# A change to a kernel

A Trainium2 kernel in raw Bass. Each change is traced through the code before it is run; then its result is given, and at the end why.

## The inputs

From the reference program:

~~~python
D_MODEL = 1024
BATCH = 1
SEQ = 512
DEPTH = 1
CHUNK = 64
D_MIX = D_MODEL
HEAD_DIM = 64
D_RWKV = D_MIX // 2
D_SB = D_MIX - D_RWKV
H_RWKV = D_RWKV // HEAD_DIM
H_SB = D_SB // HEAD_DIM
DECAY_LORA = 64
ICLR_LORA = 64
GATE_LORA = 128
VRES_LORA = 32
C_RWKV = 3 * D_RWKV + DECAY_LORA + ICLR_LORA + GATE_LORA
C_IN = C_RWKV + 3 * D_SB
SB_BLOCK = 128
N_EXPERTS = 32
TOP_K = 4
D_FF_EXPERT = D_MODEL
SWIGLU_ALPHA = 1.702
SWIGLU_LIMIT = 7.0
MOE_BLOCK = 128
NORM_EPS = 1e-6
GN_EPS = 1e-5 * HEAD_DIM
L2_EPS = 1e-12
CONV_WIDTH_A = D_MODEL // 2
CONV_K = 3
N_HEADS = 8
N_KV_GROUPS = 2
HEADS_PER_GROUP = N_HEADS // N_KV_GROUPS
ATTN_WIDTH = N_HEADS * HEAD_DIM
KV_WIDTH = N_KV_GROUPS * HEAD_DIM
CMP_BLOCK = 32
CMP_STRIDE = 16
SEL_BLOCK = 64
N_SEL = 16
WINDOW = 512
Q_BLOCK = 128
N_NSA_BRANCH = 3
ROPE_THETA = 10000.0
D_FF = 2816
N_MERGE = 2
EPS = 1e-6
NEG = -1e30
FORCE = 1e9
IN_COLS = sum(SPLIT_SIZES)
_drawn_inputs = setup_inputs
def setup_inputs(seed=0):
    out = dict(first_inputs(seed))
    for name, value in second_inputs(seed + 1).items():
        if name != "x":
            out[name + "_2"] = value
    return out
def setup_inputs(seed=0):
    import zlib
    import numpy as np
    out = dict(_drawn_inputs(seed))
    spreads = {}
    factors = {'norm1_g': 4.444,
     'decay_up': 2.854,
     'iclr_a0': 3.349,
     'k_k': 15.176,
     'lnx_w': 29.619,
     'lnx_b': 28.436,
     'q_norm_g': 6.024,
     'k_norm_g': 8.0,
     'sb_out_g': 18.217,
     'router_b': 15.018,
     'exp_b1': 8.0,
     'exp_b2': 25.41,
     'norm1_g_2': 3.165,
     'q_norm_g_2': 34.812,
     'k_norm_g_2': 34.208,
     'cmp_k_pe_2': 23.743,
     'cmp_v_pe_2': 33.072,
     'norm2_g_2': 15.36,
     'ffn_conv_b_2': 22.551,
     'norm2_g': 4.672}
    for name, (base, spread) in spreads.items():
        noise = np.random.default_rng([zlib.crc32(name.encode()), seed]).standard_normal(out[name].shape)
        drawn = base * np.exp(spread * noise) if base else spread * noise
        out[name] = jnp.asarray(drawn.astype(out[name].dtype))
    for name, factor in factors.items():
        out[name] = (out[name] * factor).astype(out[name].dtype)
    return out
~~~

## The kernel

This version passes the check below. Parts that the changes do not touch are left out, as marked.

~~~python
from contextlib import ExitStack
import numpy as np
import concourse.bass as bass
from concourse import mybir
ALU = mybir.AluOpType
ACT = mybir.ActivationFunctionType
AX = mybir.AxisListType
F32 = mybir.dt.float32
I32 = mybir.dt.int32
U32 = mybir.dt.uint32
BF16 = mybir.dt.bfloat16
P = 128
T = 512
D = 1024
KD = D // P
# ... lines 16 to 19 left out
TOP_K = 4
# ... lines 21 to 24 left out
KF = FF2 // P
# ... lines 26 to 36 left out
MAX_CHUNK = 4096
SLOTS = 6
# ... lines 39 to 52 left out
    at, out = 0, {}
# ... lines 54 to 91 left out
    at = CONST_AT["eps"]
# ... lines 93 to 98 left out
class Plan:
    def __init__(self, keys, fixed):
        self.at = {k: i for i, k in enumerate(keys)}
# ... lines 102 to 110 left out
    def bank(self, key):
        return self.banks[key]
    def turn(self, key):
        return self.turns[key]
# ... lines 115 to 122 left out
    return order
A_B, A_C, A_X, Q2, KC, KV2, G_NSA, G_MERGE = 0, 512, 1024, 1536, 2048, 2304, 2816, 2840
def second_chunks():
    out = [("q2", ("q2", 3)), ("kv2", ("kv2", 3)), ("kc", ("g2", 3)), ("ac", ("ac", 3)), (("mg", 0), ("mg", 3, 0)), (("mg", 1), ("mg", 7, 0)),
# ... lines 127 to 135 stand in the diff
    return 4 if p % 8 == 0 else 2
def loop_fills():
    ends, total = [], 0
    for key in LOOP_FILLS:
        total += 4 if key[0] == "mg" else KD
        ends.append(total)
# ... lines 142 to 147 left out
WIN_CUTS = [0, 512, 1024, 1536, 1792, 2304, 2816, 3328]
WIN_TILES = [range(0, 4), range(4, 8), range(8, 12), range(12, 14), range(14, 18), range(18, 22)]
WIN_LAST = [("z", t[-1]) for t in WIN_TILES] + [("v", NT - 1)]
def program(nc, a, out):
# ... lines 152 to 154 left out
    keys = [("z", m) for m in range(22)] + [("v", t) for t in range(NT)]
# ... lines 156 to 165 left out
    for j in range(2):
        keys += [("mg", 4 + 2 * j, 0), ("mg", 5 + 2 * j, 0)] + [(n, t) for n in ("qkT", "kkT") for t in (2 * j, 2 * j + 1)]
    keys += [("cs", 0, 0), ("cs", 0, 1)]
    for t, key in enumerate([("ac", 2), ("ac", 3), ("ax", 0), ("ax", 1)]):
        keys += [key] + [("cs", t + 1, g) for g in range(2) if t < NT - 1] + [("cT", t, i) for i in range(2)]
    keys += [("ax", 2)] + LOOP_FILLS
    keys += [("ybT", t) for t in range(NT - 1)] + [("mg", 0, 1), ("ybT", NT - 1), ("mg", 1, 1)]
    for m in range(KD):
        keys += [("mg", m, 3)] + [("mg", m + 2, 1)] * (m + 2 < KD)
    fixed = {key: 6 + i % 2 for i, key in enumerate([("ac", 2), ("ac", 3), ("ax", 0), ("ax", 1), ("ax", 2)] + LOOP_FILLS)}
    fixed.update({("ybT", t): 2 + t for t in range(NT)})
# ... lines 177 to 183 stand in the diff
    fixed.update({("wo", m): 2 + m % 6 for m in range(KD)})
    plan = Plan(keys, fixed)
    fills_done = loop_fills()
    with ExitStack() as ctx:
        def sb(name, shape, dt=F32):
            return ctx.enter_context(nc.sbuf_tensor(name, shape, dt))
        def sem(name):
            return ctx.enter_context(nc.semaphore(name))
        ring = sb("ring", [P, SLOTS * MAX_CHUNK])
        xT = sb("xT", [P, KD, T])
        hT = sb("hT", [P, KD, T])
        cst = sb("cst", [P, CONST_N])
        vec = sb("vec", [P, VEC_N])
        arena = sb("arena", [P, 32 * T])
# ... lines 198 to 203 left out
        bank = [psum[:, i * T:(i + 1) * T] for i in range(8)]
# ... lines 205 to 209 left out
        def A(i, n=1):
            return arena[:, i * T:(i + n) * T]
        def R(i, n=1):
            return ring[:, i * T:(i + n) * T]
# ... lines 214 to 217 left out
        cst_in, vec_in, x_in, up_in = (sem(n) for n in ("cst_in", "vec_in", "x_in", "up_in"))
        slot_in = [sem(f"slot_in{s}") for s in range(SLOTS)]
        wo_in, rw_in = sem("wo_in"), sem("rw_in")
        ada_used = sem("ada_used")
        evac = [sem(f"evac{i}") for i in range(8)]
        filled = sem("filled")
        sq_ready, ss_done, rs_ready, h_ready = (sem(n) for n in ("sq_ready", "ss_done", "rs_ready", "h_ready"))
        sig_c, cond_ready, mod_mm, z_scaled = (sem(n) for n in ("sig_c", "cond_ready", "mod_mm", "z_scaled"))
        gates_lo, kk0_ready, kk2_ready, rk_ready, mid_ready, exp_ready = (sem(n) for n in (
            "gates_lo", "kk0_ready", "kk2_ready", "rk_ready", "mid_ready", "exp_ready"))
        prep_done = sem("prep_done")
        t1_mm, t1_sb, xn_mm, x_sb, xt_mm, xt_sb = (sem(n) for n in ("t1_mm", "t1_sb", "xn_mm", "x_sb", "xt_mm", "xt_sb"))
        inv_mm, inv_sb, am_mm, am_sb, y_sb, inverse_ready = (sem(n) for n in (
            "inv_mm", "inv_sb", "am_mm", "am_sb", "y_sb", "inverse_ready"))
        w_mm, w_sb, u_mm, u_sb, y_mm, s_mm, s_sb = (sem(n) for n in (
            "w_mm", "w_sb", "u_mm", "u_sb", "y_mm", "s_mm", "s_sb"))
        var_ready, std_ready, yn_ready = sem("var_ready"), sem("std_ready"), sem("yn_ready")
        mix_ready = sem("mix_ready")
        qk2_ready, qkn_ready = sem("qk2_ready"), sem("qkn_ready")
        l_mm, ln_ready, sp_ready, r_mm, r_masked, wt_ready, o_mm, o_sb = (sem(n) for n in (
            "l_mm", "ln_ready", "sp_ready", "r_mm", "r_masked", "wt_ready", "o_mm", "o_sb"))
        on_ready = sem("on_ready")
        dve_chain, act_chain = sem("dve_chain"), sem("act_chain")
        top_ready, eg_ready, route_ready, npass_ready = (sem(n) for n in (
            "top_ready", "eg_ready", "route_ready", "npass_ready"))
        w1_in = [sem(f"w1_in{k}") for k in range(KD)]
        w2_in = [sem(f"w2_in{q}") for q in range(QT4)]
        h2_out, rows_in, y_out, b2_in, idx_used, y_free = (sem(n) for n in ("h2_out", "rows_in", "y_out", "b2_in", "idx_used", "y_free"))
        b1_in, w1_free, w2_free = (sem(n) for n in ("b1_in", "w1_free", "w2_free"))
        oh_ready, idx_mm, idx_f, idx_sb, gx_mm, gx_sb, glu_ready, lin_ready, sig_ready, act_ready = (sem(n) for n in (
            "oh_ready", "idx_mm", "idx_f", "idx_sb", "gx_mm", "gx_sb", "glu_ready", "lin_ready", "sig_ready", "act_ready"))
        aT_mm, aT_sb, ye_sb = (sem(n) for n in ("aT_mm", "aT_sb", "ye_sb"))
        rows_ready, mix_mm, sum_ready, sum_chain, choice_chain, passed = (sem(n) for n in (
            "rows_ready", "mix_mm", "sum_ready", "sum_chain", "choice_chain", "passed"))
        yr_in = [sem(f"yr_in{t}") for t in range(NT)]
# ... lines 253 to 267 stand in the diff
        up_wa, up_g = A(26), A(27)
        acc = [A(28), A(29)]
        rstd = A(30)
        KR = R(16, 8).rearrange("p (c j t) -> p c j t", c=4, j=2)
        ktT = R(24, 4).rearrange("p (c t) -> p c t", c=4)
        btT = R(28, 4).rearrange("p (c t) -> p c t", c=4)
        bonus = R(32, 4).rearrange("p (c t) -> p c t", c=4)
        gT = R(36, 4).rearrange("p (c t) -> p c t", c=4)
        aT = R(40, 4).rearrange("p (c t) -> p c t", c=4)
        kkT = R(44, 4).rearrange("p (c t) -> p c t", c=4)
# ... lines 278 to 280 left out
        hflat = hT[:, :, :].rearrange("p k t -> p (k t)")
# ... lines 282 to 335 left out
        YR = [A(i, 2) for i in (14, 16, 18, 20, 0, 2, 4, 6, 8, 10, 12, 22, 24, 30, 14, 16)]
# ... lines 337 to 375 left out
        yb_tmp = A(9)
        crow = [A(28)[:, i * 256:i * 256 + 248] for i in range(2)]
        cPT = A(30, 2).rearrange("p (h q) -> p h q", h=NH)
        u_pos = sb("u_pos", [P, NT], I32)
# ... lines 380 to 385 stand in the diff
        csum = attn[:, 224:232]
        cmx = attn[:, 232:240]
        gs = attn[:, 240:248]
        cstat = attn[:, 250:254]
# ... lines 390 to 400 left out
            return 16 * t + 2 * (c + 4 * g) + j
        chunks2 = second_chunks()
        place2, total = {}, [16 * sum(v == s for v in slot_of.values()) for s in range(SLOTS)]
        last_in = {}
# ... lines 405 to 417 stand in the diff
            x, lo = ((0, 0), (1, 0), (2, 0), (1, 384))[kt]
            return bank[first + x][:, lo:lo + T - P * kt]
        def sb_logits(kt):
            return sb_part(2, kt)
# ... lines 422 to 424 left out
        def sb_e(h, kt):
            at = (h % 2) * 1280 + (0, 512, 896, 1152)[kt]
            return ring[:, at:at + T - P * kt]
# ... lines 428 to 430 left out
        wo_slot = lambda i: R(24 - 8 * i, 8).rearrange("p (k n) -> p k n", k=4)
        o_tok = R(8, 4).rearrange("p (t n) -> p t n", t=4)
# ... lines 433 to 436 left out
                out += [("am", k + 2, r) for r in range(4)] if k + 2 < NT else []
            return out
        def pieces_of(h):
            pieces = ["logits"] * (h + 1 < NH) + ["low", "high"] + ["values"] * (h > 0)
# ... lines 441 to 446 stand in the diff
        @block.sync
        def _(sp):
            sp.dma_start(cst[:, :], a["consts"]).then_inc(cst_in, 16)
            sp.dma_start(vec[:, :], a["vecs"]).then_inc(vec_in, 16)
            sp.dma_start(xT[:, :, :], a["xT"]).then_inc(x_in, 16)
# ... lines 452 to 457 left out
            for n, (kind, i) in enumerate(chunks):
# ... lines 459 to 465 left out
                lo, hi = (512 * i, 512 * i + 512) if kind == "ada" else (WIN_CUTS[i], WIN_CUTS[i + 1])
                src = (ada_w if kind == "ada" else w_in)[:, :, lo:hi]
                dst = ring[:, s * MAX_CHUNK:s * MAX_CHUNK + KD * (hi - lo)].rearrange("p (k n) -> p k n", k=KD)
                sp.dma_start(dst, src).then_inc(slot_in[s], 16)
# ... lines 470 to 510 left out
            w_fo = a["w_ffn_out_2"][0].rearrange("(k p) n -> p k n", p=P)
# ... lines 512 to 515 left out
            for name, _ in chunks2:
                if before[name]:
                    sp.wait_ge(filled, plan.at[before[name]] + 1)
                got = slot_in[place2[name][0]]
                if name == "q2":
                    sp.dma_start(slot2(name, KD, 512), w_in2[:, :, Q2:Q2 + 512]).then_inc(got, 16)
                elif name == "kv2":
                    sp.dma_start(slot2(name, KD, 512), w_in2[:, :, KV2:KV2 + 512]).then_inc(got, 16)
                elif name == "kc":
                    sp.dma_start(slot2(name, KD, 280)[:, :, 0:256], w_in2[:, :, KC:KC + 256]).then_inc(got, 16)
                    sp.dma_start(slot2(name, KD, 280)[:, :, 256:280], w_in2[:, :, G_NSA:G_NSA + 24]).then_inc(got, 16)
                elif name in ("ac", "ax", "ab"):
                    at = {"ac": A_C, "ax": A_X, "ab": A_B}[name]
                    sp.dma_start(slot2(name, KD, 512), w_in2[:, :, at:at + 512]).then_inc(got, 16)
                elif name in ("wa", "wb"):
                    sp.dma_start(slot2(name, 4, D), w_a if name == "wa" else w_b).then_inc(got, 16)
                elif name[0] == "mg":
                    at = G_MERGE + name[1] * 512
                    sp.dma_start(slot2(name, KD, 512), w_in2[:, :, at:at + 512]).then_inc(got, 16)
                elif name[0] == "w_o":
                    sp.dma_start(slot2(name, 4, D), w_o[:, 4 * name[1]:4 * name[1] + 4, :]).then_inc(got, 16)
                elif name[0] == "fi":
# ... lines 538 to 550 stand in the diff
            pool.sem_inc(idx_used, 1)
            pool.sem_inc(y_free, 1)
            pool.wait_ge(h2_out, 16)
            pool.wait_ge(npass_ready, 1)
# ... lines 555 to 562 left out
            def store(j, e):
                pool.wait_ge(ye_sb, j * EXPERTS + (e + 2))
                pool.sem_inc(pool_turn, 1)
                for q in range(QT4):
                    dst = y_rows[bass.ds(e, 1)][:, :, :, q * 256:(q + 1) * 256].rearrange("a s i n -> i (a s) n")
                    pool.dma_start(dst, Y[q * SG:(q + 1) * SG]).then_inc(y_out, 16)
# ... lines 569 to 588 left out
            pool.wait_ge(x2_ready, 1)
# ... lines 590 to 596 left out
        def _(act):
# ... lines 598 to 602 left out
            def take(key, *args, **kw):
                act.wait_ge(filled, plan.at[key] + 1)
                act.activation(args[0], bank[plan.bank(key)][:, :] if len(args) < 3 else args[2], args[1], **kw)\
                   .then_inc(evac[plan.bank(key)], 1)
            def squares(stage):
                for k in range(KD):
                    act.activation(hT[:, k, :], xT[:, k, :], ACT.Square).then_inc(sq_ready, 1)
            def root(stage):
                act.wait_ge(ss_done, stage + 1)
                act.activation(rstd, bank[4][:, :], ACT.Sqrt, scale=1.0 / D, bias=eps(0)).then_inc(rs_ready, 1)
# ... lines 613 to 795 left out
            for j in range(2):
                for m in (4 + 2 * j, 5 + 2 * j):
                    take(("mg", m, 0), mix2(m), ACT.Sigmoid)
                for t in (2 * j, 2 * j + 1):
                    b = plan.bank(("qkT", t))
                    act.wait_ge(filled, plan.at["qkT", t] + 1)
                    act.activation(QT[:, :, t * P:(t + 1) * P], bank[b][:, :].rearrange("p (c q) -> p c q", c=4), ACT.Copy).then_inc(evac[b], 1)
                for t in (2 * j, 2 * j + 1):
                    b = plan.bank(("kkT", t))
                    act.wait_ge(filled, plan.at["kkT", t] + 1)
                    act.activation(A(14, 2).rearrange("p (b n) -> p b n", b=2)[:, :, t * P:(t + 1) * P],
                                   bank[b][:, 0:256].rearrange("p (b n) -> p b n", b=2), ACT.Copy).then_inc(evac[b], 1)
# ... lines 808 to 810 left out
            def take_turned_weights(t):
                if t:
                    act.wait_ge(co_mm, t)
                for i in range(2):
                    b = plan.bank(("cT", t, i))
                    act.wait_ge(filled, plan.at["cT", t, i] + 1)
                    act.activation(cPT[0:N_CMP, 4 * i:4 * i + 4, :].rearrange("p h q -> p (h q)"), bank[b][0:N_CMP, :], ACT.Copy)\
                       .then_inc(evac[b], 1)
            def take_compressed(t):
                act.wait_ge(co_mm, t + 1)
                act.activation(yb_tok[:, t, :], bank[4 + t % 2][:, :], ACT.Copy).then_inc(co_sb, 1)
# ... lines 822 to 830 left out
            def turned(p):
                n = (p // 8 + 1) * P
                for g in range(2):
# ... lines 834 to 836 left out
                    act.activation(PTb[g][:, 0:n], bank[4 + g][:, 0:n], ACT.Copy).then_inc(pt_sb, 1)
# ... lines 838 to 854 left out
            def take_mixed(t):
                b = plan.bank(("ybT", t))
                act.wait_ge(filled, plan.at["ybT", t] + 1)
                act.activation(ybT[:, :, t * P:(t + 1) * P], bank[b][:, :].rearrange("p (c q) -> p c q", c=4), ACT.Copy).then_inc(evac[b], 1)
            for t in range(NT - 1):
                take_mixed(t)
            for m in range(KD):
                if m == 1:
                    take_mixed(NT - 1)
                if m >= 4:
                    act.wait_ge(mg_ready, m - 3)
                take(("mg", m, 1), gate2(m), ACT.Sigmoid)
            for k in range(KD):
# ... lines 868 to 881 stand in the diff
            def link(ins):
                chained[0] += 1
                ins.then_inc(dve_chain, 1)
                dve.wait_ge(dve_chain, chained[0])
            counts = {}
            def link_to(ins, signal, n=1):
                counts[signal.name] = counts.get(signal.name, 0) + n
                ins.then_inc(signal, n)
                dve.wait_ge(signal, counts[signal.name])
            def link_evac(ins, key):
                ins.then_inc(evac[plan.bank(key)], 1)
# ... lines 893 to 899 left out
            def conv(dst, src, w, bias, signal=None):
                if bias is None:
                    link(dve.tensor_scalar(dst, src, w[2], None, ALU.mult))
                else:
                    link(dve.tensor_scalar(dst, src, w[2], bias, ALU.mult, ALU.add))
                link(dve.scalar_tensor_tensor(out=dst[:, 1:T], in0=src[:, 0:T - 1], scalar=w[1], in1=dst[:, 1:T], op0=ALU.mult, op1=ALU.add))
                ins = dve.scalar_tensor_tensor(out=dst[:, 2:T], in0=src[:, 0:T - 2], scalar=w[0], in1=dst[:, 2:T], op0=ALU.mult, op1=ALU.add)
                if signal is None:
# ... lines 908 to 918 stand in the diff
                for k in range(KD):
                    dve.scalar_tensor_tensor(out=hT[:, k, :], in0=xT[:, k, :], scalar=col(name, k), in1=rstd,
                                             op0=ALU.mult, op1=ALU.mult).then_inc(h_ready, 1)
            def norm_scale(stage, scale, shift):
                dve.wait_ge(rs_ready, stage + 1)
                link(dve.reciprocal(rstd, rstd))
                for k in range(KD):
                    ins = dve.tensor_tensor(hT[:, k, :], xT[:, k, :], rstd, ALU.mult)
                link(ins)
                for k in range(KD):
                    dve.tensor_scalar(hT[:, k, :], hT[:, k, :], scale(k), shift(k), ALU.mult, ALU.add).then_inc(h_ready, 1)
# ... lines 930 to 951 left out
            def ada(n):
                s = slot_of["ada", n]
                dve.wait_ge(slot_in[s], 16 * load_of["ada", n])
# ... lines 955 to 974 left out
            for m in range(NZ):
                b = plan.bank(("z", m))
                dve.wait_ge(z_scaled, m + 1)
                dve.scalar_tensor_tensor(out=zs(m)[:, 1:T], in0=bank[b][:, 0:T - 1], scalar=col("shift_mu", m),
                                         in1=zs(m)[:, 1:T], op0=ALU.mult, op1=ALU.add).then_inc(evac[b], 1)
# ... lines 980 to 1276 left out
            with dve.Fori(0, passes) as j:
# ... lines 1278 to 1299 left out
                for t in range(NT):
                    dve.wait_ge(yr_in[t], j * (16 * TOP_K) + 16 * TOP_K)
                    total = YR[t * TOP_K]
# ... lines 1303 to 1361 left out
            for t in range(NT):
# ... lines 1363 to 1369 left out
                dst = q_tok[:, t, :].rearrange("p (c j d) -> p j c d", j=2, c=4)
# ... lines 1371 to 1449 left out
            for p in range(1, PAIRS):
# ... lines 1451 to 1453 left out
                for key in fills_done[p - 1]:
# ... lines 1455 to 1464 left out
                    else:
# ... lines 1466 to 1468 left out
                        dve.tensor_tensor(mix2(m), mix2(m), bank[b][:, :], ALU.mult).then_inc(evac[b], 1)
# ... lines 1470 to 1472 left out
            dve.tensor_tensor(mix2(KD - 1), mix2(KD - 1), bank[b][:, :], ALU.mult).then_inc(evac[b], 1)
            combine(NT - 1)
            for m in range(KD):
                b = plan.bank(("mg", m, 3))
                tile_evacuated(dve, ("mg", m, 1))
                dve.wait_ge(filled, plan.at["mg", m, 3] + 1)
# ... lines 1479 to 1500 stand in the diff
            def turn(key, parts, rows=P):
                b = plan.bank(key)
                pe.wait_ge(evac[b], plan.turn(key))
                for c, x in enumerate(parts):
                    ins = pe.transpose(bank[b][0:rows, c * P:(c + 1) * P], x, ident)
                ins.then_inc(filled, 1)
            def fill(key, parts, cols=T):
                b = plan.bank(key)
                if plan.turn(key):
                    pe.wait_ge(evac[b], plan.turn(key))
                dst = bank[b][:, 0:cols]
                for i, (l, r) in enumerate(parts):
                    ins = mm(dst, l, r, start=(i == 0), stop=(i == len(parts) - 1))
                ins.then_inc(filled, 1)
# ... lines 1515 to 1529 left out
            for i in range(7):
# ... lines 1531 to 1533 left out
                pe.wait_ge(slot_in[s], 16 * load_of["win", i])
                pe.wait_ge(h_ready, KD)
# ... lines 1536 to 1554 left out
            def head_sums(key, tiles, ready):
                b = plan.bank(key)
                if plan.turn(key):
                    pe.wait_ge(evac[b], plan.turn(key))
# ... lines 1559 to 1566 left out
            for c in range(4):
                mm(bank[4 + c][:, :], head_back[:, c * P:(c + 1) * P], kkr, start=True, stop=True).then_inc(filled, 1)
# ... lines 1569 to 1690 left out
            def logits(h, new, again):
# ... lines 1692 to 1701 left out
                for kt in (0, 1, 3, 2):
                    if new:
                        ins = mm(sb_logits(kt), k_sb[hp, c, kt * P:(kt + 1) * P], q_sb[hp, c, kt * P:T], start=(kt != 3), stop=True,
                                 skip_group_check=True)
                        if kt == 2:
                            ins.then_inc(l_mm, 1)
                    if again:
                        mm(sb_sums(kt), k_sb[gp, d, kt * P:(kt + 1) * P], q_sb[gp, d, kt * P:T], start=(kt != 3), stop=True,
                           skip_group_check=True)
            def sums(h, kts):
                pe.wait_ge(sp_ready, h * NT + NT)
                for kt in kts:
                    dst = sb_sums(kt)
# ... lines 1715 to 1837 left out
            def rows(j, e):
# ... lines 1839 to 1841 left out
                for k in range(KD):
                    if k % 2 == 0:
                        pe.wait_ge(w2_in[k // 2], it * 16 + 16)
                    for s in range(GROUPS):
                        for q in range(QT4):
                            ins = mm(bank[3 + s // 2][q * SG:(q + 1) * SG, (s % 2) * 256:(s % 2 + 1) * 256], aT2k[:, s, k % 2, k // 2, :],
                                     w2_slot(k)[:, q * 256:(q + 1) * 256], start=(k == 0 and s != 1), stop=(k == KD - 1),
                                     skip_group_check=True)
                            if s == GROUPS - 1:
                                ins.then_inc(w2_free, 1)
            with pe.Fori(0, passes) as j:
# ... lines 1853 to 1872 left out
                for t in range(NT):
                    pe.wait_ge(sum_ready, j * NT + (t + 1))
                    total = YR[t * TOP_K]
                    for m in range(KD):
                        ins = mm(bank[m][:, t * P:(t + 1) * P], total[:, m * P:(m + 1) * P], ident, start=False, stop=True,
                                 skip_group_check=True)
# ... lines 1879 to 2005 left out
            def loop_products():
                for key in LOOP_FILLS:
# ... lines 2008 to 2021 left out
                    pe.wait_ge(evac[b], plan.turn(key))
# ... lines 2023 to 2069 left out
            loaded2(pe, "wb")
            wb = slot2("wb", 4, D)
            for m in range(KD):
                fill(("mg", m, 3), [(wb[:, k, m * P:(m + 1) * P], ybT[:, k, :]) for k in range(4)])
                if m + 2 < KD:
                    merge_gate(m + 2, 1)
            for j in range(2):
                loaded2(pe, ("w_o", j))
            pe.wait_ge(mg_ready, KD)
# ... lines 2079 to 2102 stand in the diff
    def cols(x):
        return np.asarray(x).reshape(-1, P).T
    def twice(x):
        return np.concatenate([x, x], 0)
    i = inputs
    v = dict(c=cols(i["c"]), norm1_g=cols(i["norm1_g"]), norm2_g=cols(i["norm2_g"]), ada_b=cols(i["ada_b"]),
             shift_mu=cols(i["shift_mu"]), decay_w0=cols(i["decay_w0"]), iclr_a0=cols(i["iclr_a0"]), k_k=cols(i["k_k"]),
             k_a=cols(i["k_a"]), r_k=cols(i["r_k"]), lnx_w=cols(i["lnx_w"]), lnx_b=cols(i["lnx_b"]),
             sb_out_g=cols(i["sb_out_g"]), q_norm_g=twice(i["q_norm_g"].T), k_norm_g=twice(i["k_norm_g"].T),
# ... lines 2112 to 2117 left out
    arrays = dict(vecs=vecs, consts=constants(),
                  xT=np.ascontiguousarray(i["x"][0].T.reshape(KD, P, T).transpose(1, 0, 2)))
# ... lines 2120 to 2131 left out
~~~

## The check

Each version is built for the chip and then run in the instruction-level simulator with its race detector on. The run must end, and the outputs must be finite and agree with the reference within bounds. A version can fail by a data race, a semaphore race, a deadlock, NaN or inf, wrong values, a read of memory that it has not written, or a refusal by the build. The simulator fills memory that was never written with NaN and refuses most reads of bytes that still belong to an earlier tile.

## Change 1, to the kernel above

~~~diff
--- before.py
+++ after.py
@@ -127,9 +127,17 @@
            ("ax", ("ax", 3)), ("ab", ("ab", 3)), ("wa", ("mg", KD - 1, 2)), (("mg", 2), ("mg", 3, 1)), (("mg", 3), ("mg", 7, 1)),
            ("wb", ("mg", KD - 1, 3))]
     out += [(("w_o", j), ("w_o", KD - 1)) for j in range(2)]
-    out += [(("fi", j), ("gu", 2 * j + 1, 1)) for j in range(KF // 2)]
-    out += [(("fo", j), None) for j in range(6)]
+    out += [(("fi", j), ("gu", 2 * j + 1, 3)) for j in range(KF // 2)]
     return out
+def half_products(count):
+    out = [(0, 1), (1, 1), (0, 2), (1, 2), (0, 6), (0, 5), (0, 7), (1, 6), (0, 4), (0, 3), (1, 5), (1, 7)]
+    for m in range(2, count):
+        out += [(m, 1), (m - 1, 4), (m - 1, 3), (m, 2), (m, 6), (m, 5), (m, 7)]
+    return out + [(count - 1, 4), (count - 1, 3)]
+def down_loads():
+    before = [[("gu", KF - 5, 3)] * 2, [("gu", KF - 3, 3)] * 2, [("fd", 0, 7), ("fd", 0, 3)], [("fd", 1, 7), ("fd", 1, 3)]]
+    return [(("fo", q, i), before[q][i]) for q in range(KD // 2) for i in range(2)]
+HALF = T // 2
 PAIRS = 8 * NT
 LOOP_FILLS = [("ax", 3)] + [("ab", c) for c in range(4)] + [("mg", m, 2) for m in range(KD)]
 def loop_steps(p):
@@ -177,7 +185,10 @@
     fixed.update({("mg", m, 1): 6 + m % 2 for m in range(KD)})
     fixed.update({("mg", m, 3): 2 + m % 2 for m in range(KD)})
     keys += [("w_o", m) for m in range(KD)]
-    keys += [("gu", m, i) for m in range(KF) for i in range(2)]
+    for name, count in (("gu", KF), ("fd", KD // 2)):
+        keys += [(name, m, n) for m, n in half_products(count)]
+        for m in range(count):
+            fixed.update({(name, m, n): {2: 6, 3: 2, 5: 2}.get(n, 0) + m % 2 for n in range(1, 8)})
     fixed.update({("kkb", c): 4 + c for c in range(4)})
     for t in range(NT):
         fixed["yT", t] = fixed["oT", t] = t % 2
@@ -253,15 +264,14 @@
         moe_chain, pool_turn = sem("moe_chain"), sem("pool_turn")
         cw_in, pos_in = sem("cw_in"), sem("pos_in")
         angles, trig_ready = sem("angles"), sem("trig_ready")
-        x2_ready = sem("x2_ready")
+        x2_ready, sums_ready = sem("x2_ready"), sem("sums_ready")
         qn_sq, qn_rt, q_ready, k_ready, kc_sq, kc_rt, kc_ready = (sem(n) for n in (
             "qn_sq", "qn_rt", "q_ready", "k_ready", "kc_sq", "kc_rt", "kc_ready"))
         cs_ready, cp_exp, cp_ready, co_mm, co_sb = (sem(n) for n in ("cs_ready", "cp_exp", "cp_ready", "co_mm", "co_sb"))
         s2_mm, mx_ready, p_ready, pt_mm, pt_sb, o2_mm, yb_ready = (sem(n) for n in (
             "s2_mm", "mx_ready", "p_ready", "pt_mm", "pt_sb", "o2_mm", "yb_ready"))
         hid_mm, hid_sb, kvc_mm = (sem(n) for n in ("hid_mm", "hid_sb", "kvc_mm"))
-        mg_ready, conv_ready, silu_ready, fo_mm, fo_sb, out_sent = (sem(n) for n in (
-            "mg_ready", "conv_ready", "silu_ready", "fo_mm", "fo_sb", "out_sent"))
+        mg_ready, conv_ready, silu_ready, out_sent = (sem(n) for n in ("mg_ready", "conv_ready", "silu_ready", "out_sent"))
         zs = lambda m, n=1: A(m, n)
         q_sb, k_sb = A(14, 4).rearrange("p (c t) -> p c t", c=4), A(18, 4).rearrange("p (c t) -> p c t", c=4)
         v_sb = A(22, 4).rearrange("p (t n) -> p t n", t=4)
@@ -380,6 +390,13 @@
         mix2 = lambda m: A(20 + m)
         gate2 = lambda m: A(16 + m % 4)
         actT = lambda m: A(m)
+        first_sum = lambda m: A(28)[:, m % 2 * HALF:(m % 2 + 1) * HALF]
+        second_sum = lambda m: A(29)[:, m % 2 * HALF:(m % 2 + 1) * HALF]
+        third_sum = lambda m: A(30)[:, m % 2 * HALF:(m % 2 + 1) * HALF]
+        late_up = lambda m: A(31)[:, m % 2 * HALF:(m % 2 + 1) * HALF]
+        h_sum = lambda i: R(32 + 2 * i, 2).rearrange("p (k t) -> p k t", k=4)
+        h_part = lambda k, t: hT[:, 4 * k:4 * k + 4, t * HALF:(t + 1) * HALF]
+        w_sum = lambda m, i: R(40 + 4 * (m % 2) + i).rearrange("p (k n) -> p k n", k=4)
         nsa_gate = attn[:, 0:96].rearrange("p (t g) -> p t g", t=NT)
         nmax = attn[:, 96:160]
         psum_ = attn[:, 160:224]
@@ -405,13 +422,43 @@
         before = {}
         for n, (name, reader) in enumerate(chunks2):
             s = n % SLOTS
+            if name[0] == "fi":
+                s = (2 + name[1]) % 4
             before[name] = last_in.get(s)
             last_in[s] = reader
             total[s] += 16 * (2 if name == "kc" or name[0] == "fi" else 1)
             place2[name] = (s, total[s])
+        for name, reader in down_loads():
+            s = 1 + 2 * (name[1] % 2)
+            before[name] = reader
+            total[s] += 16
+            place2[name] = (s, total[s])
+        HK = KF // 2
+        act_all = arena[:, 0:KF * T].rearrange("p (k t) -> p k t", t=T)
+        a_part = lambda k, t: act_all[:, HK * k:HK * (k + 1), t * HALF:(t + 1) * HALF]
+        room = [hflat.rearrange("p (k t) -> p k t", t=HALF), A(KF, 10).rearrange("p (k t) -> p k t", t=HALF)]
+        T1_down = room[0][:, 0:HK, :]
+        T2_down = [room[0][:, HK:16, :], room[1][:, 0:2 * HK - 16, :]]
+        T4_down = [room[1][:, 6:HK, :], room[1][:, HK:HK + 6, :]]
+        def a_sum(i, k):
+            if i == 1:
+                return T2_down[k >= 5][:, k - 5 * (k >= 5), :]
+            if i == 3:
+                return T4_down[k >= 5][:, k - 5 * (k >= 5), :]
+            return T1_down[:, k, :] if i == 0 else a_part(0, 1)[:, k, :]
+        def down_w(q, k, f):
+            at = MAX_CHUNK + (q % 2) * 2 * HK * 256 + k * HK * 256
+            return ring[:, at:at + HK * 256].rearrange("p (k n) -> p k n", n=256)[:, :, f * P:(f + 1) * P]
+        def down_sum(q, i):
+            n = 4 * (q % 2) + i
+            at = MAX_CHUNK + 4 * HK * 256 + n * HK * P if n < 6 else (n - 6) * HK * P
+            return ring[:, at:at + HK * P].rearrange("p (k n) -> p k n", n=P)
         def slot2(name, k, width):
             at = place2[name][0] * MAX_CHUNK
             return ring[:, at:at + k * width].rearrange("p (k n) -> p k n", k=k)
+        def w_part(m, k, f):
+            at = f * 256 + (m % 2) * P
+            return slot2(("fi", m // 2), KD, 512)[:, 4 * k:4 * k + 4, at:at + P]
         def loaded2(eng, name):
             eng.wait_ge(slot_in[place2[name][0]], place2[name][1])
         def sb_part(first, kt):
@@ -441,6 +488,9 @@
             at = sum(4 - (i == 0) for i in range(h))
             steps = recurrence_steps()
             return [(x, steps[at + n] if at + n < len(steps) else None) for n, x in enumerate(pieces)]
+        ACT_DONE = 4 * KD + 5
+        def sums_down(q, i):
+            return 4 * KF + (((1, 2, 3, 6), (4, 5, 7, 8))[q][i] if q < 2 else 4 * q + i + 1)
         block = ctx.enter_context(nc.Block())
         def tile_evacuated(eng, key):
             eng.wait_ge(evac[plan.bank(key)], plan.turn(key) + 1)
@@ -538,13 +588,20 @@
                     for i in range(2):
                         at = i * FF2 + name[1] * 256
                         sp.dma_start(slot2(name, KD, 512)[:, :, i * 256:(i + 1) * 256], w_fi[:, :, at:at + 256]).then_inc(got, 16)
-                else:
-                    lo, hi = 4 * name[1], min(4 * name[1] + 4, KF)
-                    sp.dma_start(slot2(name, hi - lo, D), w_fo[:, lo:hi, :]).then_inc(got, 16)
             o = out.rearrange("(k p) t -> p k t", p=P)
-            for m in range(KD):
-                sp.wait_ge(fo_sb, m + 1)
-                sp.dma_start(o[:, m, :], xT[:, m, :]).then_inc(out_sent, 16)
+            for name, reader in down_loads():
+                q, i = name[1:]
+                sp.wait_ge(filled, plan.at[reader] + 1)
+                at = MAX_CHUNK + (q % 2) * 2 * HK * 256 + i * HK * 256
+                sp.dma_start(ring[:, at:at + HK * 256].rearrange("p (k n) -> p k n", n=256),
+                             w_fo[:, HK * i:HK * (i + 1), q * 256:(q + 1) * 256]).then_inc(slot_in[place2[name][0]], 16)
+            for q in range(KD // 2):
+                tile_evacuated(sp, ("fd", q, 4))
+                tile_evacuated(sp, ("fd", q, 5))
+                sp.dma_start(o[:, 2 * q + 1, :], xT[:, 2 * q + 1, :]).then_inc(out_sent, 16)
+                tile_evacuated(sp, ("fd", q, 3))
+                tile_evacuated(sp, ("fd", q, 2))
+                sp.dma_start(o[:, 2 * q, :], xT[:, 2 * q, :]).then_inc(out_sent, 16)
             sp.wait_ge(out_sent, 16 * KD)
         @block.gpsimd
         def _(pool):
@@ -868,14 +925,33 @@
                 tile_evacuated(act, ("w_o", k))
             squares(3)
             root(3)
-            for m in range(KF):
+            def keep(m, n, dst, reader):
                 if m >= 2:
-                    act.wait_ge(conv_ready, m - 1)
-                take(("gu", m, 0), A(22 + m % 2), ACT.Copy)
+                    tile_evacuated(act, ("gu", m - 2, reader))
+                key = ("gu", m, n)
+                take(key, dst, ACT.Copy, bank[plan.bank(key)][:, 0:HALF])
+            def silu(m):
                 act.wait_ge(conv_ready, m + 1)
                 if m >= 2:
-                    tile_evacuated(act, ("gu", m - 2, 1))
+                    tile_evacuated(act, ("gu", m - 2, 4))
                 act.activation(A(26 + m % 2), A(24 + m % 2), ACT.Silu).then_inc(silu_ready, 1)
+            keep(0, 1, first_sum(0), 2)
+            keep(1, 1, first_sum(1), 2)
+            keep(0, 6, second_sum(0), 3)
+            keep(0, 7, third_sum(0), 5)
+            keep(1, 6, second_sum(1), 3)
+            silu(0)
+            for m in range(1, KF):
+                keep(m, 7, third_sum(m), 5)
+                if m + 1 < KF:
+                    keep(m + 1, 1, first_sum(m + 1), 2)
+                    silu(m)
+                if m + 1 < KF:
+                    keep(m + 1, 6, second_sum(m + 1), 3)
+            tile_evacuated(act, ("gu", KF - 1, 2))
+            key = ("gu", KF - 1, 4)
+            take(key, first_sum(KF - 1), ACT.Copy, bank[plan.bank(key)][:, 0:HALF])
+            silu(KF - 1)
         @block.vector
         def _(dve):
             chained = [0]
@@ -908,11 +984,48 @@
                     link(ins)
                 else:
                     ins.then_inc(signal, 1)
+            def add_product(m, n, dst, kept):
+                key = ("gu", m, n)
+                b = plan.bank(key)
+                dve.wait_ge(filled, plan.at[key] + 1)
+                tile_evacuated(dve, ("gu", m, kept[1]))
+                dve.tensor_tensor(dst, kept[0], bank[b][:, 0:HALF], ALU.add).then_inc(evac[b], 1)
+            def gate_low(m):
+                add_product(m, 2, A(22 + m % 2)[:, 0:HALF], (first_sum(m), 1))
+            def gate_high(m):
+                add_product(m, 3, A(22 + m % 2)[:, HALF:T], (second_sum(m), 6))
+            def up_high(m):
+                add_product(m, 5, late_up(m), (third_sum(m), 7))
             def gated(m):
-                b = plan.bank(("gu", m, 1))
+                key = ("gu", m, 4)
+                b = plan.bank(key)
                 dve.wait_ge(silu_ready, m + 1)
-                dve.wait_ge(filled, plan.at["gu", m, 1] + 1)
-                dve.tensor_tensor(actT(m), A(26 + m % 2), bank[b][:, :], ALU.mult).then_inc(evac[b], 1)
+                tile_evacuated(dve, ("gu", m, 5))
+                dve.tensor_tensor(actT(m)[:, HALF:T], A(26 + m % 2)[:, HALF:T], late_up(m), ALU.mult)
+                if m == KF - 1:
+                    tile_evacuated(dve, key)
+                    dve.tensor_tensor(actT(m)[:, 0:HALF], A(26 + m % 2)[:, 0:HALF], first_sum(m), ALU.mult).then_inc(h_ready, 1)
+                else:
+                    dve.wait_ge(filled, plan.at[key] + 1)
+                    dve.tensor_tensor(actT(m)[:, 0:HALF], A(26 + m % 2)[:, 0:HALF], bank[b][:, 0:HALF], ALU.mult).then_inc(evac[b], 1)
+            def sum_h():
+                dve.wait_ge(h_ready, 4 * KD)
+                dve.tensor_tensor(h_sum(0), h_part(0, 1), h_part(0, 0), ALU.subtract).then_inc(h_ready, 1)
+                dve.tensor_tensor(h_sum(2), h_part(1, 1), h_part(0, 1), ALU.subtract).then_inc(h_ready, 1)
+                dve.wait_ge(h_ready, 4 * KD + 1)
+                dve.tensor_tensor(h_sum(1), h_part(1, 1), h_sum(0), ALU.subtract).then_inc(h_ready, 1)
+                dve.wait_ge(h_ready, 4 * KD + 3)
+                dve.tensor_tensor(h_sum(3), h_part(1, 0), h_sum(1), ALU.subtract).then_inc(h_ready, 1)
+            def sum_w(m):
+                if m >= 2:
+                    dve.wait_ge(filled, plan.at["gu", m - 2, 3] + 1)
+                loaded2(dve, ("fi", m // 2))
+                dve.tensor_tensor(w_sum(m, 0), w_part(m, 0, 1), w_part(m, 1, 1), ALU.add).then_inc(sums_ready, 1)
+                dve.tensor_tensor(w_sum(m, 2), w_part(m, 0, 0), w_part(m, 0, 1), ALU.subtract).then_inc(sums_ready, 1)
+                dve.wait_ge(sums_ready, 4 * m + 1)
+                dve.tensor_tensor(w_sum(m, 1), w_sum(m, 0), w_part(m, 0, 0), ALU.subtract).then_inc(sums_ready, 1)
+                dve.wait_ge(sums_ready, 4 * m + 3)
+                dve.tensor_tensor(w_sum(m, 3), w_part(m, 1, 0), w_sum(m, 1), ALU.subtract).then_inc(sums_ready, 1)
             def norm_plain(stage, name):
                 dve.wait_ge(rs_ready, stage + 1)
                 link(dve.reciprocal(rstd, rstd))
@@ -1479,22 +1592,95 @@
                 link_evac(dve.tensor_tensor(gate2(m), gate2(m), bank[b][:, :], ALU.mult), ("mg", m, 3))
                 tile_evacuated(dve, ("mg", m, 2))
                 dve.tensor_tensor(mix2(m), mix2(m), gate2(m), ALU.add).then_inc(mg_ready, 1)
+            sum_w(0)
+            sum_w(1)
             for m in range(KD):
                 b = plan.bank(("w_o", m))
                 dve.wait_ge(filled, plan.at["w_o", m] + 1)
                 dve.tensor_tensor(xT[:, m, :], xT[:, m, :], bank[b][:, :], ALU.add).then_inc(evac[b], 1)
             norm_plain(3, "norm2_g_2")
+            sum_h()
+            gate_low(0)
+            gate_low(1)
+            up_high(0)
             for m in range(KF):
-                tile_evacuated(dve, ("gu", m, 0))
+                gate_high(m)
+                tile_evacuated(dve, ("gu", m, 2))
+                tile_evacuated(dve, ("gu", m, 3))
                 if m >= 2:
                     dve.wait_ge(silu_ready, m - 1)
                 conv(A(24 + m % 2), A(22 + m % 2), [col("ffn_conv_w_2", KF * j + m) for j in range(3)], col("ffn_conv_b_2", m), conv_ready)
-                if m:
-                    gated(m - 1)
-            gated(KF - 1)
-            for m in range(KD):
-                dve.wait_ge(fo_mm, m + 1)
-                dve.tensor_tensor(xT[:, m, :], xT[:, m, :], bank[m][:, :], ALU.add).then_inc(fo_sb, 1)
+                if 1 <= m < KF - 1:
+                    gate_low(m + 1)
+                gated(m)
+                if m + 2 < KF:
+                    sum_w(m + 2)
+                if m + 1 < KF:
+                    up_high(m + 1)
+            def sum_act(i):
+                if i == 0:
+                    ops = [(T1_down, a_part(0, 1), a_part(0, 0))]
+                elif i == 1:
+                    dve.wait_ge(h_ready, ACT_DONE + 1)
+                    ops = [(T2_down[0], a_part(1, 1)[:, 0:5], T1_down[:, 0:5]), (T2_down[1], a_part(1, 1)[:, 5:HK], T1_down[:, 5:HK])]
+                elif i == 2:
+                    ops = [(a_part(0, 1), a_part(1, 1), a_part(0, 1))]
+                else:
+                    dve.wait_ge(h_ready, ACT_DONE + 3)
+                    ops = [(T4_down[0], a_part(1, 0)[:, 0:5], T2_down[0]), (T4_down[1], a_part(1, 0)[:, 5:HK], T2_down[1])]
+                for dst, x, y in ops:
+                    dve.tensor_tensor(dst, x, y, ALU.subtract).then_inc(h_ready, 1)
+            def sum_down(q, i):
+                first = sums_down(q, 0)
+                if i == 0:
+                    if q >= 2:
+                        dve.wait_ge(filled, plan.at["fd", q - 2, 3] + 1)
+                    for k in range(2):
+                        loaded2(dve, ("fo", q, k))
+                    ins = dve.tensor_tensor(down_sum(q, 0), down_w(q, 0, 1), down_w(q, 1, 1), ALU.add)
+                elif i == 1:
+                    dve.wait_ge(sums_ready, sums_down(q, 0))
+                    ins = dve.tensor_tensor(down_sum(q, 1), down_sum(q, 0), down_w(q, 0, 0), ALU.subtract)
+                elif i == 2:
+                    ins = dve.tensor_tensor(down_sum(q, 2), down_w(q, 0, 0), down_w(q, 0, 1), ALU.subtract)
+                else:
+                    dve.wait_ge(sums_ready, sums_down(q, 1))
+                    ins = dve.tensor_tensor(down_sum(q, 3), down_w(q, 1, 0), down_sum(q, 1), ALU.subtract)
+                ins.then_inc(sums_ready, 1)
+            def add_down(q, n):
+                key = ("fd", q, n)
+                b = plan.bank(key)
+                f, t, after = {1: (0, 0, None), 2: (0, 0, 1), 6: (0, 1, None), 3: (0, 1, 6), 5: (1, 1, None), 7: (1, 1, 5), 4: (1, 0, None)}[n]
+                if after:
+                    tile_evacuated(dve, ("fd", q, after))
+                dve.wait_ge(filled, plan.at[key] + 1)
+                x = xT[:, 2 * q + f, t * HALF:(t + 1) * HALF]
+                dve.tensor_tensor(x, x, bank[b][:, 0:HALF], ALU.add).then_inc(evac[b], 1)
+            sum_act(0)
+            add_down(0, 1)
+            sum_act(1)
+            sum_down(0, 0)
+            sum_down(0, 1)
+            sum_down(0, 2)
+            sum_act(2)
+            add_down(1, 1)
+            add_down(0, 2)
+            add_down(1, 2)
+            add_down(0, 6)
+            sum_down(1, 0)
+            sum_down(1, 1)
+            sum_act(3)
+            add_down(0, 5)
+            add_down(0, 7)
+            sum_down(0, 3)
+            add_down(1, 6)
+            sum_down(1, 2)
+            sum_down(1, 3)
+            for q, n in half_products(KD // 2)[8:]:
+                add_down(q, n)
+                if (q, n) in ((1, 7), (2, 5)):
+                    for i in range(4):
+                        sum_down(q + 1, i)
         @block.tensor
         def _(pe):
             mm = pe.matmul
@@ -2079,24 +2265,56 @@
             for m in range(KD):
                 fill(("w_o", m), [(slot2(("w_o", k // 4), 4, D)[:, k % 4, m * P:(m + 1) * P], mix2(k)) for k in range(KD)])
             mean_square(3)
-            for m in range(KF):
-                if m % 2 == 0:
+            def half_product(m, n):
+                key = ("gu", m, n)
+                b = plan.bank(key)
+                pe.wait_ge(evac[b], plan.turn(key))
+                left, right, summed = {
+                    1: (w_part(m, 0, 0), h_part(0, 0), 0), 2: (w_part(m, 1, 0), h_part(1, 0), 0),
+                    3: (w_sum(m, 3), h_part(1, 1), 4), 4: (w_part(m, 1, 1), h_sum(3), 0),
+                    5: (w_sum(m, 0), h_sum(0), 1), 6: (w_sum(m, 1), h_sum(1), 3), 7: (w_sum(m, 2), h_sum(2), 2)}[n]
+                if n == 1:
                     loaded2(pe, ("fi", m // 2))
-                pe.wait_ge(h_ready, 4 * KD)
-                w = slot2(("fi", m // 2), KD, 512)
-                at = (m % 2) * P
-                for i in range(2):
-                    fill(("gu", m, i), [(w[:, k, 256 * i + at:256 * i + at + P], hT[:, k, :]) for k in range(KD)])
-            for m in range(KF):
-                tile_evacuated(pe, ("gu", m, 1))
-            for k in range(KF):
-                if k % 4 == 0:
-                    loaded2(pe, ("fo", k // 4))
-                w = slot2(("fo", k // 4), min(4, KF - 4 * (k // 4)), D)
-                for m in range(KD):
-                    ins = mm(bank[m][:, :], w[:, k % 4, m * P:(m + 1) * P], actT(k), start=(k == 0), stop=(k == KF - 1))
-                    if k == KF - 1:
-                        ins.then_inc(fo_mm, 1)
+                    pe.wait_ge(h_ready, 3 * KD + 4)
+                elif n == 2:
+                    pe.wait_ge(h_ready, 4 * KD)
+                elif n == 4:
+                    pe.wait_ge(h_ready, 4 * KD + 4)
+                else:
+                    pe.wait_ge(h_ready, 4 * KD + {3: 0, 5: 1, 6: 3, 7: 2}[n])
+                    pe.wait_ge(sums_ready, 4 * m + summed)
+                for k in range(4):
+                    ins = mm(bank[b][:, 0:HALF], left[:, k, :], right[:, k, :], start=(k == 0 and n in (1, 2, 5)), stop=(k == 3),
+                             skip_group_check=True)
+                ins.then_inc(filled, 1)
+            for m, n in half_products(KF):
+                half_product(m, n)
+            def down_product(q, n):
+                key = ("fd", q, n)
+                b = plan.bank(key)
+                pe.wait_ge(evac[b], plan.turn(key))
+                if n == 1:
+                    loaded2(pe, ("fo", q, 0))
+                elif n == 2:
+                    loaded2(pe, ("fo", q, 1))
+                    pe.wait_ge(h_ready, ACT_DONE)
+                elif n == 4:
+                    pe.wait_ge(h_ready, ACT_DONE + 6)
+                else:
+                    pe.wait_ge(h_ready, ACT_DONE + {3: 0, 5: 1, 6: 3, 7: 4}[n])
+                    pe.wait_ge(sums_ready, sums_down(q, {3: 3, 5: 0, 6: 1, 7: 2}[n]))
+                if (q, n) == (0, 1):
+                    for m in range(HK):
+                        tile_evacuated(pe, ("gu", m, 4))
+                for k in range(HK):
+                    left = {1: (0, 0), 2: (1, 0), 4: (1, 1)}.get(n)
+                    left = down_w(q, *left)[:, k, :] if left else down_sum(q, {3: 3, 5: 0, 6: 1, 7: 2}[n])[:, k, :]
+                    right = {1: (0, 0), 2: (1, 0), 3: (1, 1)}.get(n)
+                    right = a_part(*right)[:, k, :] if right else a_sum({4: 3, 5: 0, 6: 1, 7: 2}[n], k)
+                    ins = mm(bank[b][:, 0:HALF], left, right, start=(k == 0 and n in (1, 2, 5)), stop=(k == HK - 1), skip_group_check=True)
+                ins.then_inc(filled, 1)
+            for q, n in half_products(KD // 2):
+                down_product(q, n)
 def kernel(**inputs):
     import concourse.bacc as _bacc
     from concourse.bass_utils import run_bass_kernel_spmd as _run
~~~

### Trace

1. Hunks in order.
   - `second_chunks`: `fi` readers become `("gu", 2j+1, 3)`; `fo` chunks go. `half_products`, `down_loads` and `HALF`=256 are new.
   - Keys: seven products per `gu` and `fd` tile, on fixed banks 0-3, 6, 7.
   - Semaphores: `sums_ready` added; `fo_mm`, `fo_sb` removed.
   - Views: sums in A(28)-A(31); `h_sum` in R(32)-R(39); `w_sum` in R(40)-R(47).
   - Placement: `fi` in ring slots 0-3; `fo` blocks on `slot_in[1]` and `slot_in[3]`; `down_w`, `down_sum`, `T1_down`, `T2_down`, `T4_down`.
   - `sums_down` and `ACT_DONE`=37. SP: new loads and stores.
   - ACT: `keep`, `silu`. DVE: `add_product`, `sum_h`, `sum_w`, `sum_act`, `sum_down`, `add_down`. PE: `half_product`, `down_product`.

2. Is the algebra right? W11=w(0,0), W12=w(1,0), W21=w(0,1), W22=w(1,1). `w_sum` 0..3 are W21+W22, S1-W11, W11-W21, W12-S2. `h_sum` 0..3 are H12-H11, H22-T1, H22-H12, H21-T2.
   - Bank 0 accumulates P1, +P6, +P7, +P4, started only at n=1. Bank 2 holds P5, +P3. Bank 6 holds P2.
   - Gate low is P1+P2. Gate high is (P1+P6)+(P5+P3). Up high is (P1+P6+P7)+P5. Up low is P1+P6+P7+P4, with T4 negated so that the plus is correct.
   - These are the Winograd identities. Odd m uses banks 1, 3, 7. Open groups never share a bank, so no start flag clears another group.

3. Do the PE, ACT and DVE orders close a cycle?
   - m=0: PE runs (0,1),(1,1),(0,2),(1,2),(0,6),(0,5),(0,7),(1,6),(0,4),(0,3). ACT keeps (0,1),(1,1),(0,6),(0,7),(1,6) before `silu(0)`. DVE does `up_high(0)`, freeing bank 2, before `gate_high(0)` waits for (0,3). This runs.
   - Middle, m=2: `sum_w(2)` and `gated(0)` come before (2,1) and (2,6) are needed. `keep(2,6)` follows `silu(1)`, which needs conv 1. That conv needs (1,3), and PE issues (1,3) before (2,6). No cycle.
   - Last, m=21: ACT waits for evac of (21,2), copies (21,4) to `first_sum(21)`, then runs `silu(21)`. DVE reads it after `tile_evacuated(dve, key)`. PE's one later gu product, (21,3), is on bank 3 and does not wait for that copy. Closed.

4. Counts. `sum_w` increments in the order S1, S3, S2, S4; PE waits for 1, 2, 3, 4 on n=5, 7, 6, 3 respectively. `sum_h` takes `h_ready` 32 to 36; the last gated product makes 37, which is `ACT_DONE`. The down sums leave 38 (T1), 40 (T2), 41 (T3), 43 (T4); PE waits for exactly these at n=5, 6, 7, 4. `sums_ready` begins this phase at 88. DVE order (0,0),(0,1),(0,2),(1,0),(1,1),(0,3),(1,2),(1,3) gives 1..8 above it, matching `sums_down`. All agree.

5. Are the temporary writes ordered? `keep` waits for readers 2, 3, 5 of m-2. `third_sum` overlaps `rstd` in A(30), but (0,7) needs `h_ready` 34, after every norm read. `w_sum` takes slot 5 after `wb`'s reader (mg,7,3), awaited in the preceding DVE loop. `h_sum` takes slot 4 after the w_o products. Conv 0 starts after (0,2) and (0,3) are evacuated. RAW on `late_up` is held by `tile_evacuated(dve, ("gu", m, 5))`.

6. Down memory, in elements. HK=11, so a block is 2816. q even covers 4096..9728 and q odd 9728..15360. fi7 and fi8 (slots 1, 2) end with (gu,17,3); fi9 (slot 3) ends with (gu,19,3). The reader waits match. `down_sum` 0..5 cover 15360..23808 and 6, 7 cover 0..2816, first written after filled (fd,0,1), so after every gu product. T1 and part of T2 lie in hT, the rest in A(22)-A(30), after (21,3) and `silu(21)`. T3 overwrites `a_part(0,1)`, which PE never reads in its original form. Closed.

7. Does the down sequence progress and store complete tiles? Before `add_down(0,6)`, T2 and S2 exist. Before `add_down(1,6)`, sum (1,1) exists. Sum (2,0) waits for (fd,0,3), already filled and added. Sum (3,0) waits for (fd,1,3), which precedes (2,5) on PE. For stores, evac of n=4 implies n=7 and n=6 on that bank; n=5, 3, 2 are awaited explicitly. Eight stores give 128 on `out_sent`. No deadlock.

8. Now the load semaphores. `down_loads` yields (fo,0,0) and (fo,0,1), both with reader (gu,17,3). Placement takes `s = 1 + 2 * (name[1] % 2)`, which ignores i, so both use `slot_in[1]`. Let B be that slot's initial total. kv2, ab, w_o1 add 48; fi3 and fi7 add 64: B+112. The targets are B+128 for (fo,0,0) and B+144 for (fo,0,1).
   SP waits once effectively, since the second wait is already satisfied, and issues both with `.then_inc(slot_in[place2[name][0]], 16)`. Both may be in flight, +32 in total.

9. Does anything wait between them? PE at n=1 has `loaded2(pe, ("fo", q, 0))`: `slot_in[1]` >= B+128. It then reads `down_w(0, 0, 0)` in P1; the B+144 wait comes only at n=2. Could another line protect P1? Its other waits are on `evac` and, through `tile_evacuated`, on gu evacuations; none concerns a load. Nothing makes SP wait for the first DMA before issuing the second.
   The Trainium skill's DMA page says a DMA's increment comes from up to 16 engines finishing independently, completion is not FIFO per issuing engine, and two DMAs in flight on one semaphore can meet the first's threshold early. So B+128 can be made of, say, 10 increments of the first load and 6 of the second, with part of 4096..6912 not landed.

10. Do earlier double loads have this shape? `kc` and `fi` also send two DMAs on one semaphore, but `place2` records only the full 32, so no wait falls between. The new code alone awaits the midpoint. It recurs on `slot_in[3]` for q=1. At q=2, (fo,2,1) waits for (fd,0,3), not for (fo,2,0), so it recurs there as well. DVE also waits for the midpoint, but follows with the full total before reading.

11. Weighing. Algebra, banks, counts, buffer reuse and progress all close. The fault is the midpoint wait on `slot_in[1]`, which increments of either `fo` load can meet. The unordered read of `down_w` follows from it and would be reported second. Doubt remains only over whether the detector treats two DMAs of one queue as ordered. The forecast is a semaphore race at fd (0,1).

Verdict before the run: it fails with a semaphore race (chance of passing: 36 in 100).

### Result

The version failed with a semaphore race.

~~~text
SemaphoreRace: PE (I-10719) waits for semaphore $105 slot_in1 >= 176, which can be met by SP (I-363) (incremented it to 176) and also by SP (I-365) (incremented it to 192): on hardware the wait may pass after either.
~~~

## Trying a fix

Steps 8 and 9 found it: `slot_in1 >= 176` is the target of `("fo", 0, 0)`, and I-363 and I-365 are likely its load and that of `("fo", 0, 1)`. Each half needs its own semaphore, at every q.

~~~diff
--- before.py
+++ after.py
@@ -430,5 +430,5 @@
             place2[name] = (s, total[s])
         for name, reader in down_loads():
-            s = 1 + 2 * (name[1] % 2)
+            s = 1 + 2 * (name[1] % 2) + name[2]
             before[name] = reader
             total[s] += 16
~~~

The halves now count on `slot_in[1]` and `slot_in[2]`, or 3 and 4; `down_w` keeps the addresses. Block q+2 loads follow PE's waits for block q. On slot 2, `fi8` is awaited before `("gu", 17, 3)`; on slot 4, chunk `("mg", 3)` is likely awaited in left-out code. Every total includes the earlier loads. The remaining risk is a hidden fault in the long sequence of sums, or values outside the bounds. Chance of passing: 80 in 100.

The patched version passed the check.

The pass confirms that one semaphore per half closes the fault at all four values of q; no version with only some pairs mended was run, and the patched version was not run on a chip. It is a cure: both loads may still overlap, the addresses and the early first product stay, and nothing is given up. That `("mg", 3)` is awaited on slot 4 remains a guess at left-out lines, which the pass supports.

## Why change 1 failed

The deciding rule is that a wait for a count proves one load only if no other load still in flight can supply that count. It comes from the checker's message, and the Trainium skill's DMA page agrees, so a chip could be harmed too (not run). Before the change, `s = n % SLOTS` put the six `fo` chunks on six different semaphores, with one load each.

The trace in hindsight. Steps 8 and 9 decided it, and their counts hold. The result settles step 11's doubt: the checker does not treat these two SP loads on one semaphore, with no wait for the first between them, as ordered. The claim that the read of `down_w` would be reported second is a guess that no run shows.

Step 10 names q=1 and q=2. The same wait stands at q=3, where `("fd", 1, 7)` and `("fd", 1, 3)` release the two loads, and the one patched line covers it. The pass of the patched version also supports the closings of steps 2 to 7 in the simulator. The initial total B rests on left-out lines.

To carry over. When one load is split into two DMAs and a consumer starts after the first, check that each half has its own semaphore, or that the second is issued only after the first has landed. Otherwise a wait for the intermediate count is not proof of the first half.
